# Two-layer transformer trunk with differential attention, latent attention and gated feed-forward

A Trainium2 kernel in Tile, and a series of changes to it. Each change is traced through the code, then its result is given.

The kernel keeps the residual `h` feature-major in SBUF and, per layer, runs four differential heads, four latent-attention heads, the output projection and a gated feed-forward block. Most matmul operands are split, by `split` or by the same two steps written out, into F32R high and low parts, and `mm3` adds three products of them in PSUM. During differential attention the residual survives only as `hh` and `hT`, while its `hpool` slot (tag `h`, one buffer) carries `scr` with the split weights and `kt`; `h` is then rebuilt by `G.tensor_add`. In the attention phases TensorE writes to four PSUM pools, `psS`, `psX`, `psT` and `psV`, ScalarE and VectorE drain them, and Tile derives the waits between these engines from tile accesses and slot releases. SBUF pools stack from both sides of a partition, of which the Trainium skill's page "SBUF — State Buffer" counts about 208 KiB as usable.

## The inputs

The reference program's inputs, by name, type and shape:

~~~text
x: float32 [1, 1024, 1024]
meta_tokens: float32 [16, 1024]
attn_norm: float32 [2, 1024]
w_in: float32 [2, 1024, 1984]
mla_q_a_norm: float32 [2, 256]
w_q_up: float32 [2, 256, 768]
mla_kv_a_norm: float32 [2, 128]
w_kv_up: float32 [2, 128, 1024]
mla_q_norm: float32 [2, 192]
mla_k_norm: float32 [2, 192]
diff_q_norm: float32 [2, 64]
diff_k_norm: float32 [2, 64]
lambda_q1: float32 [2, 64]
lambda_k1: float32 [2, 64]
lambda_q2: float32 [2, 64]
lambda_k2: float32 [2, 64]
diff_subln: float32 [2, 128]
w_o: float32 [2, 1024, 1024]
ffn_norm: float32 [2, 1024]
w_gate_up: float32 [2, 1024, 5632]
w_down: float32 [2, 2816, 1024]
~~~

## The kernel

This version passes the check below.

~~~python
import math
from contextlib import ExitStack
import concourse.bass as bass
import concourse.tile as tile
from concourse import mybir
from concourse._compat import with_exitstack
from concourse.masks import make_identity
F32 = mybir.dt.float32
F32R = mybir.dt.float32r
BF16 = mybir.dt.bfloat16
I32 = mybir.dt.int32
AF = mybir.ActivationFunctionType
ALU = mybir.AluOpType
AX = mybir.AxisListType
PSUM = bass.MemoryType.PSUM
P = 128
D = 1024
NC = D // P
DEPTH = 2
SEQ = 1024
NMETA = 16
T = SEQ + NMETA
NT = 9
EPS = 1e-6
HEADS = 4
HD = 64
NOPE = 128
QRANK = 256
KVRANK = 128
DFF = 2816
NJ = DFF // P
SC_MLA = (NOPE + HD) ** -0.5
SC_DIFF = HD ** -0.5
MAGIC = float(0x5F3759DF)
NEG = -1.0e30
GRP = 2
def tok(t):
    return (0, NMETA) if t == 0 else (NMETA + P * (t - 1), P)
PAIRS = [(0, 272, (0, 1, 2))] + [(16 + 256 * p, 256, (2 * p + 1, 2 * p + 2)) for p in (1, 2, 3)]
def r32(ap):
    return ap.bitcast(F32)
@with_exitstack
def trunk_kernel(ctx: ExitStack, tc: tile.TileContext, x, meta_tokens, attn_norm, w_in, qa_norm, w_q_up,
                 kva_norm, w_kv_up, mq_norm, mk_norm, dq_norm, dk_norm, lq1, lk1, lq2, lk2, subln, w_o,
                 ffn_norm, w_gu, w_down, rope, out):
    nc = tc.nc
    A, V, G, PE = nc.scalar, nc.vector, nc.gpsimd, nc.tensor
    dma = nc.sync.dma_start
    def pool(name, bufs=1, space=None, side=None):
        kw = {"reuse_waits": "tile"}
        if space is not None:
            kw["space"] = space
        if side is not None:
            kw["side"] = side
        return tc.tile_pool(name=name, bufs=bufs, **kw)
    const = ctx.enter_context(pool("const", side="left"))
    hpool = ctx.enter_context(pool("hres", side="left"))
    ident = const.tile([P, P], F32, name="ident")
    make_identity(nc, ident)
    identb = const.tile([P, P], BF16, name="identb")
    G.tensor_copy(identb, ident)
    maskf = const.tile([P, P], F32, name="maskf")
    G.memset(maskf, 0.0)
    G.affine_select(out=maskf, in_=maskf, pattern=[[-1, P]], compare_op=ALU.is_ge, fill=NEG,
                    base=0, channel_multiplier=1)
    maskb = const.tile([P, P], BF16, name="maskb")
    G.tensor_copy(maskb, maskf)
    ones = const.tile([P, 2], F32, name="ones")
    G.memset(ones, 1.0)
    def col(name, src, n):
        t = const.tile([P, n], F32, name=name)
        dma(out=t, in_=src.rearrange("(c p) -> p c", p=P))
        return t
    def acopy(o, i, scale=None):
        if scale is None:
            A.activation(o, i, AF.Copy)
        else:
            A.activation(o, i, AF.Copy, scale=scale)
    def split(hi, lo, src, scale=None):
        acopy(hi, src, scale)
        if scale is None:
            V.tensor_sub(lo, src, r32(hi))
        else:
            V.scalar_tensor_tensor(lo, src, scale, r32(hi), ALU.mult, ALU.subtract)
    def rsqrt(pl, y, m, n, eng=None, tag="rs"):
        eng = eng or V
        t = pl.tile([P, n], F32, tag=tag + "t", name=tag + "t")[:m.shape[0]]
        V.tensor_scalar(t.bitcast(I32), m.bitcast(I32), 1, None, ALU.logical_shift_right)
        V.tensor_scalar(y.bitcast(I32), t.bitcast(I32), -1.0, MAGIC, ALU.mult, ALU.add)
        for _ in range(3):
            eng.tensor_mul(t, y, y)
            if eng is V:
                V.scalar_tensor_tensor(t, t, -0.5, m, ALU.mult, ALU.mult)
                V.scalar_tensor_tensor(y, t, 1.5, y, ALU.add, ALU.mult)
            else:
                eng.tensor_mul(t, t, m)
                eng.tensor_scalar(t, t, -0.5, 1.5, ALU.mult, ALU.add)
                eng.tensor_mul(y, y, t)
    def mm3(ps, pairs, first=True, last=True):
        n = len(pairs)
        for k, (ah, al, bh, bl) in enumerate(pairs):
            PE.matmul(ps, lhsT=ah, rhs=bh, start=first and k == 0, stop=False)
            PE.matmul(ps, lhsT=ah, rhs=bl, start=False, stop=False)
            PE.matmul(ps, lhsT=al, rhs=bh, start=False, stop=last and k == n - 1)
    def token_sums(pl, pp, src, toks, ss, name):
        for t in toks:
            t0, n = tok(t)
            sq = pl.tile([P, NC, P], F32, tag="sq", name=f"sq{name}")
            A.activation(sq[:, :, :n], src[:, :, t0:t0 + n], AF.Square)
            for w in (4, 2, 1):
                V.tensor_add(sq[:, 0:w, :n], sq[:, 0:w, :n], sq[:, w:2 * w, :n])
            pc = pp.tile([P, 512], F32, tag="t", name=f"pc{name}")
            PE.matmul(pc[:n, 0:1], lhsT=sq[:, 0, :n], rhs=ones[:, 0:1], start=True, stop=True)
            V.tensor_copy(ss[:n, t:t + 1], pc[:n, 0:1])
    h = hpool.tile([P, NC, T], F32, tag="h", name="h")
    with pool("xin", bufs=3, side="right") as xp, pool("xps", bufs=4, space=PSUM) as xps:
        for t in range(NT):
            t0, n = tok(t)
            xt = xp.tile([P, D], F32, tag="xt", name="xt")
            dma(out=xt[:n], in_=meta_tokens if t == 0 else x[0, t0 - NMETA:t0 - NMETA + n, :])
            for g in range(2):
                pt = xps.tile([P, 4, P], F32, tag="pt", name="pt")
                for k in range(4):
                    c = 4 * g + k
                    PE.transpose(pt[:, k, :n], xt[:n, c * P:(c + 1) * P], ident[:n, :n])
                if g == 0:
                    acopy(h[:, 0:4, t0:t0 + n], pt[:, :, :n])
                else:
                    V.tensor_copy(h[:, 4:8, t0:t0 + n], pt[:, :, :n])
    for l in range(DEPTH):
        last = l == DEPTH - 1
        lam_init = 0.8 - 0.6 * math.exp(-0.3 * l)
        lctx = ctx.enter_context(ExitStack())
        lp = lctx.enter_context(pool(f"layer{l}", side="left"))
        g_attn = lp.tile([P, NC], F32, name="g_attn")
        dma(out=g_attn, in_=attn_norm[l].rearrange("(c p) -> p c", p=P))
        g_ffn = lp.tile([P, NC], F32, name="g_ffn")
        dma(out=g_ffn, in_=ffn_norm[l].rearrange("(c p) -> p c", p=P))
        g_qa = lp.tile([P, 2], F32, name="g_qa")
        dma(out=g_qa, in_=qa_norm[l].rearrange("(c p) -> p c", p=P))
        g_kva = lp.tile([P, 1], F32, name="g_kva")
        dma(out=g_kva, in_=kva_norm[l].rearrange("(c p) -> p c", p=P))
        g_q = lp.tile([P, 1], F32, name="g_q")
        dma(out=g_q, in_=mq_norm[l, 0:NOPE].rearrange("(c p) -> p c", p=P))
        g_k = lp.tile([P, 1], F32, name="g_k")
        dma(out=g_k, in_=mk_norm[l, 0:NOPE].rearrange("(c p) -> p c", p=P))
        g_qk = lp.tile([P, 1], F32, name="g_qk")
        V.tensor_mul(g_qk, g_q, g_k)
        g_sub = lp.tile([P, 1], F32, name="g_sub")
        dma(out=g_sub, in_=subln[l].rearrange("(c p) -> p c", p=P))
        V.tensor_scalar_mul(g_sub, g_sub, 1.0 - lam_init)
        lam4 = lp.tile([P, 4, HD], F32, name="lam4")
        for k, src in enumerate((lq1, lk1, lq2, lk2)):
            dma(out=lam4[:, k, :], in_=src[l].partition_broadcast(P))
        lamp = lp.tile([P, 2, HD], F32, name="lamp")
        V.tensor_mul(lamp, lam4[:, 0::2, :], lam4[:, 1::2, :])
        lams = lp.tile([P, 2], F32, name="lams")
        V.tensor_reduce(lams, lamp, AX.X, ALU.add)
        A.activation(lams, lams, AF.Exp)
        nlam = lp.tile([P, 1], F32, name="nlam")
        V.tensor_sub(nlam, lams[:, 1:2], lams[:, 0:1])
        V.tensor_scalar_add(nlam, nlam, -lam_init)
        rh = lp.tile([P, NT], F32, name="rh")
        rh2 = lp.tile([P, NT], F32, name="rh2")
        ssh = lp.tile([P, NT], F32, name="ssh")
        G.memset(ssh, 1.0)
        octx = lctx.enter_context(ExitStack())
        oTd = octx.enter_context(pool(f"od{l}", side="right")).tile([P, HEADS, T], F32, name="oTd")
        hsctx = lctx.enter_context(ExitStack())
        hsp = hsctx.enter_context(pool(f"hs{l}", side="left"))
        hh = hsp.tile([P, NC, T], F32R, name="hh")
        hT = hsp.tile([P, NC, T], F32R, name="hl")
        with pool(f"n{l}", bufs=2, side="right") as npl, pool(f"nps{l}", bufs=2, space=PSUM) as nps:
            for pr in PAIRS:
                for t in pr[2]:
                    t0, n = tok(t)
                    token_sums(npl, nps, h, (t,), ssh, "a")
                    acopy(hh[:, :, t0:t0 + n], h[:, :, t0:t0 + n])
                    V.tensor_sub(hT[:, :, t0:t0 + n], h[:, :, t0:t0 + n], r32(hh)[:, :, t0:t0 + n])
            V.tensor_scalar(ssh, ssh, 1.0 / D, EPS, ALU.mult, ALU.add)
            rsqrt(npl, rh, ssh, NT)
            V.tensor_mul(rh2, rh, rh)
        def rope_tables(pl, srcs):
            cs = pl.tile([P, 2, NT, HD], F32, tag="cs", name="cs")
            dma(out=cs, in_=rope)
            res = []
            for i, src in enumerate(srcs):
                gb = pl.tile([P, 2, HD], F32, tag=f"gb{i}", name="gb")
                dma(out=gb[:, 0, :], in_=src.partition_broadcast(P))
                dma(out=gb[:, 1, 0:32], in_=src[32:64].partition_broadcast(P))
                dma(out=gb[:, 1, 32:64], in_=src[0:32].partition_broadcast(P))
                res.append((cs, gb))
            return res
        def make_tables(pl, dst_c, dst_s, src):
            cs, gb = src
            V.tensor_mul(dst_c, cs[:, 0], gb[:, 0:1, :].to_broadcast([P, NT, HD]))
            V.tensor_mul(dst_s, cs[:, 1], gb[:, 1:2, :].to_broadcast([P, NT, HD]))
        psctx = lctx.enter_context(ExitStack())
        psS = psctx.enter_context(pool(f"psS{l}", bufs=2, space=PSUM))
        psX = psctx.enter_context(pool(f"psX{l}", bufs=2, space=PSUM))
        psT = psctx.enter_context(pool(f"psT{l}", bufs=1, space=PSUM))
        psV = psctx.enter_context(pool(f"psV{l}", bufs=1, space=PSUM))
        wk = {}
        def attention_pair(pi, nm, score_mms, sc, vt, oT, nmaps):
            c0, cn, tiles = PAIRS[pi]
            pp, pt_pool = wk["p"], wk["pt"]
            probs = []
            for t in tiles:
                if t == 0 and last:
                    continue
                t0, rows = tok(t)
                nk = t0 + rows
                qo = t0 - c0
                st = []
                if nk <= 512:
                    cuts = [[(0, nk)]]
                elif nk <= 912:
                    a = {528: 272, 656: 400, 784: 400, 912: 400}[nk]
                    cuts = [[(0, a), (a, nk - a)]]
                else:
                    cuts = [[(16, 512), (528, 512)], [(0, 16)]]
                zz = wk["small"].tile([P, 2, 2], F32, tag="zz", name="zz", bufs=4)
                for m in range(nmaps):
                    pm = pp.tile([P, T], F32, tag="pm", name=f"pm{nm}")
                    nb = wk["small"].tile([P, 2], F32, tag="nb", name="nb", bufs=4)
                    ex = []
                    for ti, cut in enumerate(cuts):
                        if ti == 0:
                            s = psS.tile([P, 1024], F32, tag="s", name=f"s{nm}")
                        else:
                            s = psX.tile([P, 512], F32, tag="x", name=f"s{nm}2")
                        base = 512 - cut[0][1] if len(cut) == 2 else 0
                        pos = base
                        for (k0, n) in cut:
                            nn = 192 if 16 < n < 192 else n
                            mms = score_mms(m, qo, rows, k0, nn)
                            diag = k0 + n == nk
                            for i, (a_, b_) in enumerate(mms):
                                if nn == 16:
                                    a_, b_ = r32(a_), r32(b_)
                                PE.matmul(s[:rows, pos:pos + nn], lhsT=a_, rhs=b_, start=i == 0,
                                          stop=(not diag) and i == len(mms) - 1)
                            if diag:
                                PE.matmul(s[:rows, pos + n - rows:pos + n], lhsT=identb[:rows, :rows],
                                          rhs=maskb[:rows, :rows], start=False, stop=True)
                            pos += n
                        V.tensor_reduce(nb[:rows, ti:ti + 1], s[:rows, base:pos], AX.X, ALU.max, negate=True)
                        ex.append((ti, cut[0][0], s, base, pos - base))
                    if len(cuts) == 2:
                        V.tensor_tensor(nb[:rows, 0:1], nb[:rows, 0:1], nb[:rows, 1:2], ALU.min)
                    V.tensor_mul(nb[:rows, 0:1], nb[:rows, 0:1], sc(m, t)[:rows])
                    for (ti, k0, s, base, ln) in ex:
                        A.activation(pm[:rows, k0:k0 + ln], s[:rows, base:base + ln], AF.Exp, bias=nb[:rows, 0:1],
                                     scale=sc(m, t)[:rows], accum_out=zz[:rows, m, ti:ti + 1])
                    probs.append((t, rows, qo, nk, m, pm))
                if len(cuts) == 2:
                    V.tensor_add(zz[:rows, 0:nmaps, 0:1], zz[:rows, 0:nmaps, 0:1], zz[:rows, 0:nmaps, 1:2])
                rz = wk["small"].tile([P, 2], F32, tag="rz", name="rz", bufs=4)
                V.reciprocal(rz[:rows, 0:nmaps], zz[:rows, 0:nmaps, 0])
                if nmaps == 1:
                    pm = probs[-1][5]
                    G.tensor_scalar(pm[:rows, 0:nk], pm[:rows, 0:nk], rz[:rows, 0:1], 1.0, ALU.mult, ALU.mult)
                else:
                    p0, p1 = probs[-2][5], probs[-1][5]
                    G.tensor_scalar(p0[:rows, 0:nk], p0[:rows, 0:nk], rz[:rows, 0:1], 1.0, ALU.mult, ALU.mult)
                    V.tensor_mul(rz[:rows, 1:2], rz[:rows, 1:2], nlam[:rows])
                    V.scalar_tensor_tensor(p0[:rows, 0:nk], p1[:rows, 0:nk], rz[:rows, 1:2], p0[:rows, 0:nk],
                                           ALU.mult, ALU.add)
                    probs.pop()
            po = psV.tile([P, 512], F32, tag="v", name=f"po{nm}")
            q_lo = 0 if (pi > 0 or not last) else NMETA
            ncols = cn - q_lo
            blocks = [(0, NMETA, 0)] + [(NMETA + P * b, P, b + 1) for b in range(2 * pi + 2)]
            groups = [[blocks[0]]] + [blocks[1 + 2 * g:3 + 2 * g] for g in range(pi + 1)]
            if pi == 0:
                groups = [[b] for b in blocks]
            done = 0
            for grp in groups:
                kn = grp[0][1]
                w = ncols if pi == 0 else 256
                pst = psT.tile([P, 512], F32, tag="t", name=f"pt{nm}")
                ph = pt_pool.tile([P, 512], F32R, tag="ph", name=f"ph{nm}")
                pl_ = pt_pool.tile([P, 512], F32R, tag="pl", name=f"pl{nm}")
                cov = []
                for gi, (k0, kn, vi) in enumerate(grp):
                    for (t, rows, qo, nk, m, pm) in probs:
                        o = gi * w + qo - q_lo
                        if k0 < nk:
                            PE.transpose(pst[:kn, o:o + rows], pm[:rows, k0:k0 + kn], ident[:rows, :rows])
                            cov.append((o, rows))
                        else:
                            G.memset(r32(ph)[:kn, o:o + rows], 0.0)
                            G.memset(r32(pl_)[:kn, o:o + rows], 0.0)
                rng = []
                for (o, n) in sorted(cov):
                    if rng and rng[-1][0] + rng[-1][1] == o:
                        rng[-1][1] += n
                    else:
                        rng.append([o, n])
                for (o, n) in rng:
                    split(ph[:kn, o:o + n], pl_[:kn, o:o + n], pst[:kn, o:o + n])
                for gi, (k0, kn, vi) in enumerate(grp):
                    vh, vl = vt[:kn, vi, 0, :], vt[:kn, vi, 1, :]
                    bh, bl = ph[:kn, gi * w:gi * w + ncols], pl_[:kn, gi * w:gi * w + ncols]
                    mm3(po[:, 0:ncols], [(vh, vl, bh, bl)], first=done == 0, last=done == len(blocks) - 1)
                    done += 1
            acopy(oT[:, c0 + q_lo:c0 + cn], po[:, 0:ncols])
        with ExitStack() as dctx:
            tp = dctx.enter_context(pool(f"dtab{l}", side="right"))
            cg = tp.tile([P, NT, 2, HD], F32, name="cg")
            sg = tp.tile([P, NT, 2, HD], F32, name="sg")
            with pool(f"dts{l}", side="right") as tsp:
                tb = rope_tables(tsp, (dq_norm[l], dk_norm[l]))
                for i in range(2):
                    make_tables(tsp, cg[:, :, i, :], sg[:, :, i, :], tb[i])
            wp = dctx.enter_context(pool(f"dw{l}", side="right"))
            kp = dctx.enter_context(pool(f"dk{l}", side="right"))
            qp = dctx.enter_context(pool(f"dq{l}", bufs=2, side="right"))
            xp = dctx.enter_context(pool(f"dx{l}", bufs=2, side="right"))
            wk["small"] = dctx.enter_context(pool(f"dsm{l}", bufs=3, side="right"))
            wk["p"] = dctx.enter_context(pool(f"dp{l}", bufs=5, side="right"))
            wk["pt"] = dctx.enter_context(pool(f"dpt{l}", bufs=2, side="right"))
            sm = wk["small"]
            scr = hpool.tile([P, NC * T], F32R, tag="h", name="scr")
            kt = scr[:, 16 * 384:16 * 384 + 2 * T].rearrange("p (m t) -> p m t", m=2)
            sso = tp.tile([P, HEADS, NT], F32, name="sso")
            G.memset(sso, 1.0)
            for hd in range(HEADS):
                wh, wl = [], []
                cols = [QRANK + KVRANK + HD + 512 * i + P * hd for i in range(3)]
                for cp in range(NC // 2):
                    raw = wp.tile([P, 2, 3, P], F32, tag="raw", name="raw", bufs=3)
                    for i in range(3):
                        dma(out=raw[:, :, i, :], in_=w_in[l, 2 * cp * P:(2 * cp + 2) * P, cols[i]:cols[i] + P]
                            .rearrange("(c p) n -> p c n", p=P))
                    for k in range(2):
                        c = 2 * cp + k
                        a_ = scr[:, c * 384:(c + 1) * 384]
                        b_ = scr[:, (8 + c) * 384:(9 + c) * 384]
                        split(a_, b_, raw[:, k].rearrange("p i n -> p (i n)"), g_attn[:, c:c + 1])
                        wh.append(a_)
                        wl.append(b_)
                vt = kp.tile([P, NT, 2, P], F32R, tag="vt", name="vt", bufs=2)
                for pi, (c0, cn, tiles) in enumerate(PAIRS):
                    nt = len(tiles)
                    ss = sm.tile([P, 3, 4], F32, tag="ss", name="ss")
                    rs = sm.tile([P, 3, 4], F32, tag="rs", name="rs")
                    ys = []
                    if nt == 3:
                        G.memset(ss, 1.0)
                    for ti, t in enumerate(tiles):
                        t0, n = tok(t)
                        px = psX.tile([P, 512], F32, tag="x", name="px")
                        mm3(px[:n, 0:384], [(hh[:, c, t0:t0 + n], hT[:, c, t0:t0 + n], wh[c], wl[c]) for c in range(NC)])
                        acopy(vt[:n, t, 0, :], px[:n, 256:384], rh[:n, t:t + 1])
                        V.scalar_tensor_tensor(vt[:n, t, 1, :], px[:n, 256:384], rh[:n, t:t + 1], r32(vt)[:n, t, 0, :],
                                               ALU.mult, ALU.subtract)
                        sq = xp.tile([P, 256], F32, tag="sq", name="sq")
                        A.activation(sq[:n], px[:n, 0:256], AF.Square)
                        V.tensor_reduce(ss[:n, ti, :], sq[:n].rearrange("p (m d) -> p m d", d=HD), AX.X, ALU.add)
                        y = xp.tile([P, 2, 2, HD], F32, tag="y", name="y", bufs=4)
                        w = xp.tile([P, 2, 2, HD], F32, tag="w", name="w")
                        x4 = px[:n, 0:256].rearrange("p (i m d) -> p i m d", i=2, m=2)
                        V.tensor_mul(y[:n], x4, cg[:n, t, :, None, :].to_broadcast([n, 2, 2, HD]))
                        V.tensor_mul(w[:n, :, :, 0:32], x4[:, :, :, 32:64],
                                     sg[:n, t, :, None, 0:32].to_broadcast([n, 2, 2, 32]))
                        V.tensor_mul(w[:n, :, :, 32:64], x4[:, :, :, 0:32],
                                     sg[:n, t, :, None, 32:64].to_broadcast([n, 2, 2, 32]))
                        G.tensor_add(y[:n], y[:n], w[:n])
                        ys.append(y)
                    r2b = rh2[:, tiles[0]:tiles[0] + nt, None].to_broadcast([P, nt, 4])
                    r1b = rh[:, tiles[0]:tiles[0] + nt, None].to_broadcast([P, nt, 4])
                    V.scalar_tensor_tensor(ss[:, 0:nt], ss[:, 0:nt], 1.0 / HD, r2b, ALU.mult, ALU.mult)
                    V.tensor_scalar_add(ss[:, 0:nt], ss[:, 0:nt], EPS)
                    rsqrt(sm, rs[:, 0:nt].rearrange("p a b -> p (a b)"), ss[:, 0:nt].rearrange("p a b -> p (a b)"), 4 * nt, G)
                    G.tensor_mul(rs[:, 0:nt], rs[:, 0:nt], r1b)
                    scq = sm.tile([P, 3, 2], F32, tag="scq", name="scq")
                    V.tensor_scalar_mul(scq[:, 0:nt], rs[:, 0:nt, 0:2], SC_DIFF)
                    pq = psT.tile([P, 512], F32, tag="t", name="pq")
                    for ti, t in enumerate(tiles):
                        t0, n = tok(t)
                        PE.transpose(pq[:, t0 - c0:t0 - c0 + n], ys[ti][:n, 0].rearrange("p m d -> p (m d)"), ident[:n, :n])
                    qt = qp.tile([P, 4, 272], F32R, tag="qt", name="qt")
                    for m in range(2):
                        s_ = slice(64 * m, 64 * m + 64)
                        for d_ in (slice(0, 64), slice(64, 128)):
                            acopy(qt[d_, 2 * m, 0:cn], pq[s_, 0:cn])
                        for d_ in (slice(0, 64), slice(64, 128)):
                            V.tensor_sub(qt[d_, 2 * m + 1, 0:cn], pq[s_, 0:cn], r32(qt)[d_, 2 * m, 0:cn])
                    pk = psT.tile([P, 512], F32, tag="t", name="pk")
                    for ti, t in enumerate(tiles):
                        t0, n = tok(t)
                        for m in range(2):
                            V.tensor_scalar_mul(ys[ti][:n, 1, m, :], ys[ti][:n, 1, m, :], rs[:n, ti, 2 + m:3 + m])
                        PE.transpose(pk[:, t0 - c0:t0 - c0 + n], ys[ti][:n, 1].rearrange("p m d -> p (m d)"), ident[:n, :n])
                    for m in range(2):
                        s_ = slice(64 * m, 64 * m + 64)
                        d_ = slice(64 - 64 * m, 128 - 64 * m)
                        acopy(kt[s_, m, c0:c0 + cn], pk[s_, 0:cn])
                        V.tensor_sub(kt[d_, m, c0:c0 + cn], pk[s_, 0:cn], r32(kt)[s_, m, c0:c0 + cn])
                    def score_mms(m, qo, rows, k0, n, qt=qt, kt=kt):
                        return [(qt[:, 2 * m + i, qo:qo + rows], kt[:, m, k0:k0 + n]) for i in range(2)]
                    def sc(m, t, scq=scq, tiles=tiles):
                        ti = t - tiles[0]
                        return scq[:, ti, :] if m is None else scq[:, ti, m:m + 1]
                    attention_pair(pi, "d", score_mms, sc, vt, oTd[:, hd], 2)
                    q_lo = NMETA if (last and pi == 0) else 0
                    sqo = xp.tile([P, 272], F32, tag="sqo", name="sqo")
                    A.activation(sqo[:, q_lo:cn], oTd[:, hd, c0 + q_lo:c0 + cn], AF.Square)
                    pc = psT.tile([P, 512], F32, tag="t", name="pc")
                    for ti, t in enumerate(tiles):
                        if t == 0 and last:
                            continue
                        t0, n = tok(t)
                        PE.matmul(pc[:n, ti:ti + 1], lhsT=sqo[:, t0 - c0:t0 - c0 + n], rhs=ones[:, 0:1], start=True, stop=True)
                    for ti, t in enumerate(tiles):
                        if t == 0 and not last:
                            V.tensor_copy(sso[:NMETA, hd, 0:1], pc[:NMETA, 0:1])
                    o_ = nt - 2
                    V.tensor_copy(sso[:, hd, tiles[o_]:tiles[o_] + 2], pc[:, o_:o_ + 2])
            ssf = sso.rearrange("p h t -> p (h t)")
            V.tensor_scalar(ssf, ssf, 1.0 / P, EPS, ALU.mult, ALU.add)
            rso = tp.tile([P, HEADS * NT], F32, name="rso")
            rsqrt(sm, rso, ssf, HEADS * NT)
            pr_ = psT.tile([P, 512], F32, tag="t", name="pr_")
            PE.transpose(pr_[:HEADS * NT, 0:P], rso, ident)
            rrow = tp.tile([HEADS * NT, P], F32, name="rrow")
            V.tensor_copy(rrow, pr_[:HEADS * NT, 0:P])
            for hd in range(HEADS):
                for (c0, cn, tiles) in PAIRS:
                    pb = psX.tile([P, 512], F32, tag="x", name="pb")
                    for t in tiles:
                        if t == 0 and last:
                            continue
                        t0, n = tok(t)
                        j = hd * NT + t
                        PE.matmul(pb[:, t0 - c0:t0 - c0 + n], lhsT=ident[:HEADS * NT, j:j + 1].to_broadcast([HEADS * NT, P]),
                                  rhs=rrow[:, 0:n], start=True, stop=True)
                    q_lo = NMETA if (last and c0 == 0) else 0
                    o_ = oTd[:, hd, c0 + q_lo:c0 + cn]
                    V.scalar_tensor_tensor(o_, o_, g_sub[:, 0:1], pb[:, q_lo:cn], ALU.mult, ALU.mult)
        with ExitStack() as mctx:
            oTm = octx.enter_context(pool(f"om{l}", side="right")).tile([P, HEADS, T], F32, name="oTm")
            cp_ = mctx.enter_context(pool(f"mc{l}", side="right"))
            ch = cp_.tile([P, 3, T], F32R, name="ch")
            cl = cp_.tile([P, 3, T], F32R, name="cl")
            kr = cp_.tile([P, NT, HD], F32, name="kr")
            fc = cp_.tile([P, NT, 3], F32, name="fc")
            fc2 = cp_.tile([P, NT, 3], F32, name="fc2")
            ssc = cp_.tile([P, NT, 3], F32, name="ssc")
            cg = cp_.tile([P, NT, 2, HD], F32, name="cg")
            sg = cp_.tile([P, NT, 2, HD], F32, name="sg")
            G.memset(ssc, 1.0)
            with ExitStack() as actx:
                with pool(f"mts{l}", side="right") as tsp:
                    tb = rope_tables(tsp, (mq_norm[l, NOPE:NOPE + HD], mk_norm[l, NOPE:NOPE + HD]))
                    for i in range(2):
                        make_tables(tsp, cg[:, :, i, :], sg[:, :, i, :], tb[i])
                ap_ = actx.enter_context(pool(f"ma{l}", bufs=2, side="right"))
                wh, wl = [], []
                AW = QRANK + KVRANK + HD
                for c in range(NC):
                    raw = ap_.tile([P, AW], F32, tag="raw", name="rawa", bufs=3)
                    dma(out=raw, in_=w_in[l, c * P:(c + 1) * P, 0:AW])
                    a_ = ap_.tile([P, AW], F32R, tag="wh", name="wha", bufs=8)
                    b_ = ap_.tile([P, AW], F32R, tag="wl", name="wla", bufs=8)
                    split(a_, b_, raw, g_attn[:, c:c + 1])
                    wh.append(a_)
                    wl.append(b_)
                for t in range(NT):
                    t0, n = tok(t)
                    px = psX.tile([P, 512], F32, tag="x", name="pa")
                    mm3(px[:n, 0:AW], [(hh[:, c, t0:t0 + n], hT[:, c, t0:t0 + n], wh[c], wl[c]) for c in range(NC)])
                    cx = ap_.tile([P, AW], F32, tag="cx", name="cx", bufs=1)
                    acopy(cx[:n], px[:n, 0:AW])
                    sq = ap_.tile([P, QRANK], F32, tag="sqc", name="sqc", bufs=1)
                    for i, (a_, b_) in enumerate(((0, QRANK), (QRANK, QRANK + KVRANK), (QRANK + KVRANK, AW))):
                        A.activation(sq[:n, 0:b_ - a_], px[:n, a_:b_], AF.Square, accum_out=ssc[:n, t, i:i + 1])
                    w = ap_.tile([P, HD], F32, tag="wr", name="wr")
                    xr = px[:n, QRANK + KVRANK:AW]
                    V.tensor_mul(kr[:n, t, :], xr, cg[:n, t, 1, :])
                    V.tensor_mul(w[:n, 0:32], xr[:, 32:64], sg[:n, t, 1, 0:32])
                    V.tensor_mul(w[:n, 32:64], xr[:, 0:32], sg[:n, t, 1, 32:64])
                    V.tensor_add(kr[:n, t, :], kr[:n, t, :], w[:n])
                    pt = psT.tile([P, 512], F32, tag="t", name="pct")
                    p3 = pt[:, 0:384].rearrange("p (c n) -> p c n", c=3)
                    for c in range(3):
                        PE.transpose(p3[:, c, :n], cx[:n, c * P:(c + 1) * P], ident[:n, :n])
                    split(ch[:, :, t0:t0 + n], cl[:, :, t0:t0 + n], p3[:, :, :n])
                r2b = rh2[:, :, None].to_broadcast([P, NT, 3])
                r1b = rh[:, :, None].to_broadcast([P, NT, 3])
                V.tensor_mul(ssc, ssc, r2b)
                m3 = cp_.tile([P, NT, 3], F32, name="m3")
                V.tensor_scalar(m3[:, :, 0:1], ssc[:, :, 0:1], 1.0 / QRANK, EPS, ALU.mult, ALU.add)
                V.tensor_scalar(m3[:, :, 1:3], ssc[:, :, 1:3], 1.0 / KVRANK, EPS, ALU.mult, ALU.add)
                rsqrt(cp_, fc.rearrange("p a b -> p (a b)"), m3.rearrange("p a b -> p (a b)"), NT * 3)
                V.tensor_mul(fc, fc, r1b)
                V.tensor_mul(fc2, fc, fc)
            h = hpool.tile([P, NC, T], F32, tag="h", name="h")
            for c in range(NC):
                G.tensor_add(h[:, c, :], r32(hh)[:, c, :], r32(hT)[:, c, :])
            hsctx.close()
            wp = mctx.enter_context(pool(f"mw{l}", bufs=2, side="right"))
            kp = mctx.enter_context(pool(f"mk{l}", side="right"))
            qp = mctx.enter_context(pool(f"mq{l}", bufs=2, side="right"))
            xp = mctx.enter_context(pool(f"mx{l}", bufs=2, side="right"))
            wk["small"] = mctx.enter_context(pool(f"msm{l}", bufs=3, side="right"))
            wk["p"] = mctx.enter_context(pool(f"mp{l}", bufs=5, side="right"))
            wk["pt"] = mctx.enter_context(pool(f"mpt{l}", bufs=2, side="right"))
            sm = wk["small"]
            QW = NOPE + HD
            for hd in range(HEADS):
                rq = wp.tile([P, 2, QW], F32, tag="rq", name="rq")
                dma(out=rq, in_=w_q_up[l, :, hd * QW:(hd + 1) * QW].rearrange("(c p) n -> p c n", p=P))
                rkv = wp.tile([P, 2 * P], F32, tag="rkv", name="rkv")
                dma(out=rkv, in_=w_kv_up[l, :, hd * 256:(hd + 1) * 256])
                qh = wp.tile([P, 2, QW], F32R, tag="qh", name="qh")
                ql = wp.tile([P, 2, QW], F32R, tag="ql", name="ql")
                for c in range(2):
                    split(qh[:, c], ql[:, c], rq[:, c], g_qa[:, c:c + 1])
                kvh = wp.tile([P, 256], F32R, tag="kvh", name="kvh")
                kvl = wp.tile([P, 256], F32R, tag="kvl", name="kvl")
                split(kvh, kvl, rkv, g_kva[:, 0:1])
                kt = kp.tile([P, 3, T], F32R, tag="kt", name="mkt", bufs=1)
                vt = kp.tile([P, NT, 2, P], F32R, tag="vt", name="mvt", bufs=2)
                for pi, (c0, cn, tiles) in enumerate(PAIRS):
                    nt = len(tiles)
                    ss = sm.tile([P, 3, 2], F32, tag="ss", name="mss")
                    rs = sm.tile([P, 3, 2], F32, tag="rs", name="mrs")
                    if nt == 3:
                        G.memset(ss, 1.0)
                    ys = []
                    for ti, t in enumerate(tiles):
                        t0, n = tok(t)
                        px = psX.tile([P, 512], F32, tag="x", name="pu")
                        mm3(px[:n, 0:QW], [(ch[:, c, t0:t0 + n], cl[:, c, t0:t0 + n], qh[:, c], ql[:, c]) for c in range(2)])
                        mm3(px[:n, 256:512], [(ch[:, 2, t0:t0 + n], cl[:, 2, t0:t0 + n], kvh, kvl)])
                        fkv = fc[:n, t, 1:2]
                        acopy(vt[:n, t, 0, :], px[:n, 384:512], fkv)
                        V.scalar_tensor_tensor(vt[:n, t, 1, :], px[:n, 384:512], fkv, r32(vt)[:n, t, 0, :],
                                               ALU.mult, ALU.subtract)
                        sq = xp.tile([P, QW], F32, tag="sq", name="msq")
                        A.activation(sq[:n], px[:n, 0:QW], AF.Square, accum_out=ss[:n, ti, 0:1])
                        A.activation(sq[:n, 0:NOPE], px[:n, 256:384], AF.Square, accum_out=ss[:n, ti, 1:2])
                        y = xp.tile([P, 384], F32, tag="y", name="my", bufs=4)
                        V.tensor_copy(y[:n, 0:NOPE], px[:n, 0:NOPE])
                        V.tensor_copy(y[:n, 256:384], px[:n, 256:384])
                        w = xp.tile([P, HD], F32, tag="w", name="mw")
                        xr = px[:n, NOPE:QW]
                        V.tensor_mul(y[:n, 128:192], xr, cg[:n, t, 0, :])
                        V.tensor_mul(w[:n, 0:32], xr[:, 32:64], sg[:n, t, 0, 0:32])
                        V.tensor_mul(w[:n, 32:64], xr[:, 0:32], sg[:n, t, 0, 32:64])
                        G.tensor_add(y[:n, 128:192], y[:n, 128:192], w[:n])
                        ys.append(y)
                    ts_ = slice(tiles[0], tiles[0] + nt)
                    ssv = ss[:, 0:nt]
                    V.tensor_mul(ssv, ssv, fc2[:, ts_, 0:2])
                    V.tensor_add(ssv[:, :, 1:2], ssv[:, :, 1:2], ssc[:, ts_, 2:3])
                    V.tensor_scalar(ssv, ssv, 1.0 / QW, EPS, ALU.mult, ALU.add)
                    rsqrt(sm, rs[:, 0:nt].rearrange("p a b -> p (a b)"), ssv.rearrange("p a b -> p (a b)"), 2 * nt, G)
                    scq = sm.tile([P, 3, 1], F32, tag="scq", name="mscq")
                    V.scalar_tensor_tensor(scq[:, 0:nt], rs[:, 0:nt, 0:1], SC_MLA, fc[:, ts_, 0:1], ALU.mult, ALU.mult)
                    kf = sm.tile([P, 3, 2], F32, tag="kf", name="kf")
                    V.tensor_mul(kf[:, 0:nt, 0:1], rs[:, 0:nt, 1:2], fc[:, ts_, 1:2])
                    V.tensor_mul(kf[:, 0:nt, 1:2], rs[:, 0:nt, 1:2], rh[:, ts_, None])
                    qt = qp.tile([P, 4, 272], F32R, tag="qt", name="mqt")
                    pq = psT.tile([P, 512], F32, tag="t", name="mpq")
                    for ti, t in enumerate(tiles):
                        t0, n = tok(t)
                        PE.transpose(pq[:, t0 - c0:t0 - c0 + n], ys[ti][:n, 0:128], ident[:n, :n])
                    split(qt[:, 0, 0:cn], qt[:, 1, 0:cn], pq[:, 0:cn], g_qk[:, 0:1])
                    pk = psT.tile([P, 512], F32, tag="t", name="mpk")
                    for ti, t in enumerate(tiles):
                        t0, n = tok(t)
                        V.tensor_scalar_mul(ys[ti][:n, 256:384], ys[ti][:n, 256:384], kf[:n, ti, 0:1])
                        V.tensor_scalar_mul(ys[ti][:n, 192:256], kr[:n, t, :], kf[:n, ti, 1:2])
                        PE.transpose(pk[:, t0 - c0:t0 - c0 + n], ys[ti][:n, 256:384], ident[:n, :n])
                    split(kt[:, 0, c0:c0 + cn], kt[:, 1, c0:c0 + cn], pk[:, 0:cn])
                    pr_ = psT.tile([P, 512], F32, tag="t", name="mpr")
                    for ti, t in enumerate(tiles):
                        t0, n = tok(t)
                        PE.transpose(pr_[:, t0 - c0:t0 - c0 + n], ys[ti][:n, 128:256], ident[:n, :n])
                    a_, b_ = slice(0, 64), slice(64, 128)
                    for d_ in (a_, b_):
                        acopy(qt[d_, 2, 0:cn], pr_[a_, 0:cn])
                    for d_ in (a_, b_):
                        V.tensor_sub(qt[d_, 3, 0:cn], pr_[a_, 0:cn], r32(qt)[d_, 2, 0:cn])
                    acopy(kt[b_, 2, c0:c0 + cn], pr_[b_, 0:cn])
                    V.tensor_sub(kt[a_, 2, c0:c0 + cn], pr_[b_, 0:cn], r32(kt)[b_, 2, c0:c0 + cn])
                    def score_mms(m, qo, rows, k0, n, qt=qt, kt=kt):
                        q_ = [qt[:, i, qo:qo + rows] for i in range(4)]
                        k_ = [kt[:, i, k0:k0 + n] for i in range(3)]
                        return [(q_[0], k_[0]), (q_[0], k_[1]), (q_[1], k_[0]), (q_[2], k_[2]), (q_[3], k_[2])]
                    def sc(m, t, scq=scq, tiles=tiles):
                        return scq[:, t - tiles[0], :]
                    attention_pair(pi, "m", score_mms, sc, vt, oTm[:, hd], 1)
        psctx.close()
        CHK = [(16, 512), (528, 512)] if last else [(0, 400), (400, 384), (784, 256)]
        TCH = [(1, 2, 3, 4), (5, 6, 7, 8)] if last else [(0, 1, 2, 3), (4, 5, 6), (7, 8)]
        fctx = lctx.enter_context(ExitStack())
        fp = fctx.enter_context(pool(f"hn{l}", side="left"))
        nh = fp.tile([P, NC, T], F32R, name="nh")
        nl = fp.tile([P, NC, T], F32R, name="nl")
        ssf = fp.tile([P, NT], F32, name="ssf")
        rf = fp.tile([P, NT], F32, name="rf")
        G.memset(ssf, 1.0)
        toks = range(1, NT) if last else range(NT)
        with ExitStack() as pctx:
            wo = pctx.enter_context(pool(f"wo{l}", side="right"))
            pso = pctx.enter_context(pool(f"pso{l}", bufs=6, space=PSUM))
            for k in range(NC):
                o_ = oTm[:, k] if k < HEADS else oTd[:, k - HEADS]
                split(nh[:, k, CHK[0][0]:T], nl[:, k, CHK[0][0]:T], o_[:, CHK[0][0]:T])
            for c in range(NC):
                raw = wo.tile([P, NC, P], F32, tag="raw", name="rawo", bufs=2)
                dma(out=raw, in_=w_o[l, :, c * P:(c + 1) * P].rearrange("(k p) n -> p k n", p=P))
                a_ = wo.tile([P, NC, P], F32R, tag="wh", name="woh", bufs=2)
                b_ = wo.tile([P, NC, P], F32R, tag="wl", name="wol", bufs=2)
                split(a_, b_, raw)
                for (s0, n) in CHK:
                    po = pso.tile([P, 512], F32, tag="o", name="poo")
                    mm3(po[:, 0:n], [(a_[:, k], b_[:, k], nh[:, k, s0:s0 + n], nl[:, k, s0:s0 + n]) for k in range(NC)])
                    V.tensor_add(h[:, c, s0:s0 + n], h[:, c, s0:s0 + n], po[:, 0:n])
        octx.close()
        with ExitStack() as nctx:
            npl = nctx.enter_context(pool(f"fn{l}", bufs=2, side="right"))
            nps = nctx.enter_context(pool(f"fnps{l}", bufs=2, space=PSUM))
            token_sums(npl, nps, h, toks, ssf, "f")
            V.tensor_scalar(ssf, ssf, 1.0 / D, EPS, ALU.mult, ALU.add)
            rsqrt(npl, rf, ssf, NT)
            pr_ = nps.tile([P, 512], F32, tag="t", name="prf")
            PE.transpose(pr_[:NT, 0:P], rf, ident)
            rrow = npl.tile([NT, P], F32, tag="rrow", name="rrowf", bufs=1)
            V.tensor_copy(rrow, pr_[:NT, 0:P])
            for (s0, n), tl in zip(CHK, TCH):
                pb = nps.tile([P, 512], F32, tag="b", name="pbf")
                for t in tl:
                    t0, m = tok(t)
                    PE.matmul(pb[:, t0 - s0:t0 - s0 + m], lhsT=ident[:NT, t:t + 1].to_broadcast([NT, P]), rhs=rrow[:, 0:m],
                              start=True, stop=True)
                for c in range(NC):
                    hn = npl.tile([P, 512], F32, tag="hn", name="hn")
                    V.scalar_tensor_tensor(hn[:, 0:n], h[:, c, s0:s0 + n], g_ffn[:, c:c + 1], pb[:, 0:n], ALU.mult, ALU.mult)
                    split(nh[:, c, s0:s0 + n], nl[:, c, s0:s0 + n], hn[:, 0:n])
        with ExitStack() as gctx:
            wp = gctx.enter_context(pool(f"fw{l}", bufs=2, side="right"))
            dp = gctx.enter_context(pool(f"fd{l}", bufs=3, side="right"))
            ap_ = gctx.enter_context(pool(f"fa{l}", bufs=3, side="right"))
            tp = gctx.enter_context(pool(f"ft{l}", bufs=2, side="right"))
            psg = gctx.enter_context(pool(f"psg{l}", bufs=2, space=PSUM))
            psd = gctx.enter_context(pool(f"psd{l}", bufs=4, space=PSUM))
            for j0 in range(0, NJ, GRP):
                js = range(j0, min(j0 + GRP, NJ))
                act, dw = [], []
                for j in js:
                    raw = wp.tile([P, NC, 2, P], F32, tag="raw", name="rawg")
                    for i in range(2):
                        dma(out=raw[:, :, i, :], in_=w_gu[l, :, i * DFF + j * P:i * DFF + (j + 1) * P]
                            .rearrange("(c p) n -> p c n", p=P))
                    gh = wp.tile([P, NC, 2, P], F32R, tag="gh", name="gh")
                    gl = wp.tile([P, NC, 2, P], F32R, tag="gl", name="gl")
                    split(gh, gl, raw)
                    rd = wp.tile([P, D], F32, tag="rd", name="rd", bufs=1)
                    dma(out=rd, in_=w_down[l, j * P:(j + 1) * P, :])
                    dh = dp.tile([P, D], F32R, tag="dh", name="dh")
                    dl = dp.tile([P, D], F32R, tag="dl", name="dl")
                    split(dh, dl, rd)
                    dw.append((dh, dl))
                    ah = ap_.tile([P, T], F32R, tag="ah", name="ah")
                    al = ap_.tile([P, T], F32R, tag="al", name="al")
                    act.append((ah, al))
                    for (s0, n) in CHK:
                        pgu = []
                        for i in range(2):
                            pg = psg.tile([P, 512], F32, tag=f"g{i}", name=f"pg{i}")
                            mm3(pg[:, 0:n], [(gh[:, c, i], gl[:, c, i], nh[:, c, s0:s0 + n], nl[:, c, s0:s0 + n])
                                             for c in range(NC)])
                            pgu.append(pg)
                        sl = tp.tile([P, 512], F32, tag="sl", name="sl")
                        A.activation(sl[:, 0:n], pgu[0][:, 0:n], AF.Silu)
                        V.tensor_mul(sl[:, 0:n], sl[:, 0:n], pgu[1][:, 0:n])
                        split(ah[:, s0:s0 + n], al[:, s0:s0 + n], sl[:, 0:n])
                final = j0 + GRP >= NJ
                order = ([(c, k) for k in CHK for c in range(NC)] if final else
                         [(c, k) for c in range(NC) for k in CHK])
                for c, (s0, n) in order:
                    pd = psd.tile([P, 512], F32, tag="d", name="pd")
                    mm3(pd[:, 0:n], [(dh[:, c * P:(c + 1) * P], dl[:, c * P:(c + 1) * P], ah[:, s0:s0 + n], al[:, s0:s0 + n])
                                     for (dh, dl), (ah, al) in zip(dw, act)])
                    V.tensor_add(h[:, c, s0:s0 + n], h[:, c, s0:s0 + n], pd[:, 0:n])
        fctx.close()
        lctx.close()
    with pool("yout", bufs=3, side="right") as yp, pool("yps", bufs=4, space=PSUM) as yps:
        for t in range(1, NT):
            t0, n = tok(t)
            yt = yp.tile([P, D], F32, tag="yt", name="yt")
            for g in range(2):
                pt = yps.tile([P, 4, P], F32, tag="pt", name="py")
                for k in range(4):
                    PE.transpose(pt[:, k, :], h[:, 4 * g + k, t0:t0 + n], ident)
                if g == 0:
                    acopy(yt[:, 0:512], pt.rearrange("p a b -> p (a b)"))
                else:
                    V.tensor_copy(yt[:, 512:1024], pt.rearrange("p a b -> p (a b)"))
            dma(out=out[0, t0 - NMETA:t0 - NMETA + n, :], in_=yt)
_INS = ['x', 'meta_tokens', 'attn_norm', 'w_in', 'mla_q_a_norm', 'w_q_up', 'mla_kv_a_norm', 'w_kv_up', 'mla_q_norm',
        'mla_k_norm', 'diff_q_norm', 'diff_k_norm', 'lambda_q1', 'lambda_k1', 'lambda_q2', 'lambda_k2', 'diff_subln',
        'w_o', 'ffn_norm', 'w_gate_up', 'w_down']
_OUTS = [((1, SEQ, D), 'float32')]
def _rope_table():
    import numpy as np
    e = np.arange(0, HD, 2, dtype=np.float32) / np.float32(HD)
    inv = (np.float32(1) / np.power(10000.0, e.astype(np.float64)).astype(np.float32)).astype(np.float32)
    ang = (np.arange(T, dtype=np.float32)[:, None] * inv[None]).astype(np.float32).astype(np.float64)
    c, s = np.cos(ang).astype(np.float32), np.sin(ang).astype(np.float32)
    full = np.stack([np.concatenate([c, c], 1), np.concatenate([-s, s], 1)])
    res = np.zeros((P, 2, NT, HD), np.float32)
    for t in range(NT):
        t0, n = tok(t)
        res[:n, :, t, :] = full[:, t0:t0 + n, :].transpose(1, 0, 2)
    return res
def kernel(**inputs):
    import numpy as _np
    import concourse.bacc as _bacc
    import concourse.tile as _tile
    from concourse import mybir as _mybir
    from concourse.bass_utils import run_bass_kernel_spmd as _run
    nc = _bacc.Bacc("TRN2", target_bir_lowering=False, num_devices=1)
    arrays, args = {}, []
    feeds = [(name, inputs[name]) for name in _INS] + [('rope', _rope_table())]
    for name, arr in feeds:
        a = _np.ascontiguousarray(arr)
        arrays[f"in_{name}_dram"] = a
        args.append(nc.dram_tensor(f"in_{name}_dram", a.shape, _mybir.dt.from_np(a.dtype), kind="ExternalInput").ap())
    for i, (shape, dtype) in enumerate(_OUTS):
        dt = _mybir.dt.from_np(_np.dtype(dtype))
        args.append(nc.dram_tensor(f"out_{i}_dram", shape, dt, kind="ExternalOutput").ap())
    with _tile.TileContext(nc) as tc:
        trunk_kernel(tc, *args)
    r = _run(nc, [arrays], core_ids=[0])
    got = tuple(r.results[0][f"out_{i}_dram"] for i in range(len(_OUTS)))
    return got[0]
~~~

## The check

Each version is built for the chip and then run in the instruction-level simulator with its race detector on. The run must end, and the outputs must be finite and agree with the reference within bounds. A version can fail by a data race (a PSUM bank conflict among them), a semaphore race, a deadlock, NaN or inf, wrong values, a read of memory that it has not written, or a refusal by the build. The simulator fills memory that was never written with NaN and refuses most reads of bytes that still belong to an earlier tile. Tile gives a tile its slot at its first write; tiles of one tag take their slots in the order in which the code first writes them, while other ready work may be reordered; a deadlock over slots is found when the kernel is built.

## Change 1, to the kernel above

~~~diff
--- before.py
+++ after.py
@@ -112,7 +112,8 @@
             pc = pp.tile([P, 512], F32, tag="t", name=f"pc{name}")
             PE.matmul(pc[:n, 0:1], lhsT=sq[:, 0, :n], rhs=ones[:, 0:1], start=True, stop=True)
             V.tensor_copy(ss[:n, t:t + 1], pc[:n, 0:1])
-    h = hpool.tile([P, NC, T], F32, tag="h", name="h")
+    hT = hpool.tile([P, NC, T], F32R, name="hT")
+    h = r32(hT)
     with pool("xin", bufs=3, side="right") as xp, pool("xps", bufs=4, space=PSUM) as xps:
         for t in range(NT):
             t0, n = tok(t)
@@ -335,11 +336,12 @@
                             .rearrange("(c p) n -> p c n", p=P))
                     for k in range(2):
                         c = 2 * cp + k
-                        a_ = scr[:, c * 384:(c + 1) * 384]
-                        b_ = scr[:, (8 + c) * 384:(9 + c) * 384]
+                        a_ = wp.tile([P, 384], F32R, tag="wh", name="wh", bufs=8)
+                        b_ = wp.tile([P, 384], F32R, tag="wl", name="wl", bufs=8)
                         split(a_, b_, raw[:, k].rearrange("p i n -> p (i n)"), g_attn[:, c:c + 1])
                         wh.append(a_)
                         wl.append(b_)
+                kt = kp.tile([P, 2, T], F32R, tag="kt", name="kt", bufs=1)
                 vt = kp.tile([P, NT, 2, P], F32R, tag="vt", name="vt", bufs=2)
                 for pi, (c0, cn, tiles) in enumerate(PAIRS):
                     nt = len(tiles)
~~~

The change puts the first residual `h` in an F32R tile `hT` viewed as F32, and gives the differential-attention weights and `kt` tiles in `wp` and `kp` in place of slices of `scr`. Two things are to be checked: whether every later read of `h` reaches the tile holding the current residual, and whether all pools open together in that phase fit in an SBUF partition.

`h = r32(hT)` binds `h` to a view of the `hpool` tile. The later `hT = hsp.tile([P, NC, T], F32R, name="hl")` rebinds only the Python name `hT`, so `token_sums` and the `hh` and `hT` copies of layer 0 still read that view. The MLA phase rebinds `h` to `hpool.tile([P, NC, T], F32, tag="h", name="h")` and fills it from `hh` and `hT`. Every read reaches the current residual.

The new tile does not carry `tag="h"`, while `scr` and the later `h` do. `hres` therefore holds two tags of 8 x 1040 x 4 = 33280 bytes, 65 KiB. Beside it stand `const` 1.5, `layer0` 2, `hs0` 65, `od0` 16.25 and `dtab0` 9.8. `dw0` has three `raw` of 3 KiB and sixteen weight tiles of 1.5 KiB, 33 in all.

That makes 192.6 of 208 KiB and leaves 15.4. `dk0` is opened next with two `vt` of 9 KiB and one `kt` of 8.1, which is 26.1 KiB. It cannot be placed.

Verdict: the build refuses it.

Result: the version was refused by the build.

~~~text
ValueError: Not enough space for pool "dk0" with 26.125 kb per partition, max_allocated=0 in MemoryType.SB. There was 15.25 kb per partition left
  Pool allocated at kernel.py:318
  line 741, in kernel: trunk_kernel(tc, *args)
~~~

## Change 2, to the kernel above

~~~diff
--- before.py
+++ after.py
@@ -471,9 +471,9 @@
                     t0, n = tok(t)
                     px = psX.tile([P, 512], F32, tag="x", name="pa")
                     mm3(px[:n, 0:AW], [(hh[:, c, t0:t0 + n], hT[:, c, t0:t0 + n], wh[c], wl[c]) for c in range(NC)])
-                    cx = ap_.tile([P, AW], F32, tag="cx", name="cx", bufs=1)
+                    cx = ap_.tile([P, AW], F32, tag="cx", name="cx")
                     acopy(cx[:n], px[:n, 0:AW])
-                    sq = ap_.tile([P, QRANK], F32, tag="sqc", name="sqc", bufs=1)
+                    sq = ap_.tile([P, QRANK], F32, tag="sqc", name="sqc")
                     for i, (a_, b_) in enumerate(((0, QRANK), (QRANK, QRANK + KVRANK), (QRANK + KVRANK, AW))):
                         A.activation(sq[:n, 0:b_ - a_], px[:n, a_:b_], AF.Square, accum_out=ssc[:n, t, i:i + 1])
                     w = ap_.tile([P, HD], F32, tag="wr", name="wr")
@@ -496,9 +496,8 @@
                 rsqrt(cp_, fc.rearrange("p a b -> p (a b)"), m3.rearrange("p a b -> p (a b)"), NT * 3)
                 V.tensor_mul(fc, fc, r1b)
                 V.tensor_mul(fc2, fc, fc)
-            h = hpool.tile([P, NC, T], F32, tag="h", name="h")
             for c in range(NC):
-                G.tensor_add(h[:, c, :], r32(hh)[:, c, :], r32(hT)[:, c, :])
+                G.tensor_add(h[:, c, :], r32(hh)[:, c, :], h[:, c, :])
             hsctx.close()
             wp = mctx.enter_context(pool(f"mw{l}", bufs=2, side="right"))
             kp = mctx.enter_context(pool(f"mk{l}", side="right"))
~~~

The change gives `cx` and `sq` the pool default of two buffers, and rebuilds the residual in place from `hh` and the existing `h` instead of from `hh` and `hT` into a new tile. Two things are to be checked: whether `ma{l}` with the added buffers fits in SBUF, and whether `G.tensor_add` yields the residual from bytes `h` still owns after `scr` is written.

With two buffers each, `ma0` holds three `raw`, eight `wh`, eight `wl` and two `cx` of 448 x 4 = 1792 bytes, two `sqc` of 1024 and two `wr` of 256: 40192 bytes, 39.25 KiB. Open with it are `const` 1.5, `hres` 32.5, `layer0` 2, `hs0` 65, `od0` and `om0` at 16.25 each, and `mc0` 36.25 with `ch`, `cl`, `kr`, `cg`, `sg` and the small tables. `mts0` has closed. The sum is 169.8 of 208 KiB, so 38.2 remain and `ma0` does not fit.

The second place is faulty too. `scr` needs the single slot of tag `h`. `h` now keeps it through the projection's `V.tensor_add(h[:, c, s0:s0 + n], h[:, c, s0:s0 + n], po[:, 0:n])`; that `po` needs `oTd`, and `oTd` needs matmuls on `scr`. One slot closes the circle. The sum `hh + h` would also be about twice the residual. Pools are laid out while the kernel is traced, and slots are dealt when the TileContext exits, so the missing space is met first.

Verdict: the build refuses it.

Result: the version was refused by the build.

~~~text
ValueError: Not enough space for pool "ma0" with 39.25 kb per partition, max_allocated=0 in MemoryType.SB. There was 38.0625 kb per partition left
  Pool allocated at kernel.py:459
  line 738, in kernel: trunk_kernel(tc, *args)
~~~

## Change 3, to the kernel above

~~~diff
--- before.py
+++ after.py
@@ -340,6 +340,7 @@
                         split(a_, b_, raw[:, k].rearrange("p i n -> p (i n)"), g_attn[:, c:c + 1])
                         wh.append(a_)
                         wl.append(b_)
+                kt = kp.tile([P, 2, T], F32R, tag="kt", name="kt", bufs=1)
                 vt = kp.tile([P, NT, 2, P], F32R, tag="vt", name="vt", bufs=2)
                 for pi, (c0, cn, tiles) in enumerate(PAIRS):
                     nt = len(tiles)
@@ -452,6 +453,7 @@
             sg = cp_.tile([P, NT, 2, HD], F32, name="sg")
             G.memset(ssc, 1.0)
             with ExitStack() as actx:
+                ap_ = actx.enter_context(pool(f"ma{l}", bufs=2, side="right"))
                 with pool(f"mts{l}", side="right") as tsp:
                     tb = rope_tables(tsp, (mq_norm[l, NOPE:NOPE + HD], mk_norm[l, NOPE:NOPE + HD]))
                     for i in range(2):
~~~

The change gives differential attention's `kt` its own tile in `kp`, and opens a pool `ma{l}` before `mts{l}` while keeping the later line that opens `ma{l}`. Two things are to be checked: whether the SBUF pools open during differential attention have room for the added `kt`, and whether two pools named `ma{l}` can be open at once with all tiles taken from the second.

`kt` as a tile of `kp` takes 2 x 1040 x 4 = 8320 bytes, so `dk0` holds 18 KiB of `vt` and 8.1 of `kt`. Before the differential pools, `const` 1.5, `hres` 32.5, `layer0` 2, `hs0` 65 and `od0` 16.25 occupy 117.3 KiB. Then `dtab0` 9.8, `dw0` 9, `dk0` 26.1, `dq0` 8.5, `dx0` 10.1, `dsm0` 1.3 and `dp0` 20.3 raise this to 202.5.

`dpt0` comes last, with two `ph` and two `pl` of 512 x 4 bytes, 8 KiB together. Only about 5.5 of 208 KiB are left, so the phase lacks room and `dpt0` cannot be placed.

The first `ap_ = actx.enter_context(pool(f"ma{l}", bufs=2, side="right"))` yields a pool from which no tile is taken, because the second such line rebinds `ap_` before `raw`, `wh` and `wl` are allocated. The extra pool therefore adds no bytes. Both are opened inside `mctx`, after `dctx` has closed, so `dpt0` of layer 0 is reached before either.

Verdict: the build refuses it.

Result: the version was refused by the build.

~~~text
ValueError: Not enough space for pool "dpt0" with 8 kb per partition, max_allocated=0 in MemoryType.SB. There was 5.375 kb per partition left
  Pool allocated at kernel.py:322
  line 741, in kernel: trunk_kernel(tc, *args)
~~~

## Change 4, to the kernel above

~~~diff
--- before.py
+++ after.py
@@ -335,8 +335,8 @@
                             .rearrange("(c p) n -> p c n", p=P))
                     for k in range(2):
                         c = 2 * cp + k
-                        a_ = scr[:, c * 384:(c + 1) * 384]
-                        b_ = scr[:, (8 + c) * 384:(9 + c) * 384]
+                        a_ = wp.tile([P, 384], F32R, tag="wh", name="wh", bufs=8)
+                        b_ = wp.tile([P, 384], F32R, tag="wl", name="wl", bufs=8)
                         split(a_, b_, raw[:, k].rearrange("p i n -> p (i n)"), g_attn[:, c:c + 1])
                         wh.append(a_)
                         wl.append(b_)
@@ -452,28 +452,30 @@
             sg = cp_.tile([P, NT, 2, HD], F32, name="sg")
             G.memset(ssc, 1.0)
             with ExitStack() as actx:
+                ap_ = actx.enter_context(pool(f"ma{l}", bufs=2, side="right"))
                 with pool(f"mts{l}", side="right") as tsp:
                     tb = rope_tables(tsp, (mq_norm[l, NOPE:NOPE + HD], mk_norm[l, NOPE:NOPE + HD]))
                     for i in range(2):
                         make_tables(tsp, cg[:, :, i, :], sg[:, :, i, :], tb[i])
-                ap_ = actx.enter_context(pool(f"ma{l}", bufs=2, side="right"))
                 wh, wl = [], []
                 AW = QRANK + KVRANK + HD
-                for c in range(NC):
-                    raw = ap_.tile([P, AW], F32, tag="raw", name="rawa", bufs=3)
-                    dma(out=raw, in_=w_in[l, c * P:(c + 1) * P, 0:AW])
-                    a_ = ap_.tile([P, AW], F32R, tag="wh", name="wha", bufs=8)
-                    b_ = ap_.tile([P, AW], F32R, tag="wl", name="wla", bufs=8)
-                    split(a_, b_, raw, g_attn[:, c:c + 1])
-                    wh.append(a_)
-                    wl.append(b_)
+                for cp in range(NC // 2):
+                    raw = ap_.tile([P, 2, AW], F32, tag="raw", name="rawa", bufs=3)
+                    dma(out=raw, in_=w_in[l, 2 * cp * P:(2 * cp + 2) * P, 0:AW].rearrange("(c p) n -> p c n", p=P))
+                    for k in range(2):
+                        c = 2 * cp + k
+                        a_ = ap_.tile([P, AW], F32R, tag="wh", name="wha", bufs=8)
+                        b_ = ap_.tile([P, AW], F32R, tag="wl", name="wla", bufs=8)
+                        split(a_, b_, raw[:, k], g_attn[:, c:c + 1])
+                        wh.append(a_)
+                        wl.append(b_)
                 for t in range(NT):
                     t0, n = tok(t)
                     px = psX.tile([P, 512], F32, tag="x", name="pa")
                     mm3(px[:n, 0:AW], [(hh[:, c, t0:t0 + n], hT[:, c, t0:t0 + n], wh[c], wl[c]) for c in range(NC)])
-                    cx = ap_.tile([P, AW], F32, tag="cx", name="cx", bufs=1)
+                    cx = ap_.tile([P, AW], F32, tag="cx", name="cx")
                     acopy(cx[:n], px[:n, 0:AW])
-                    sq = ap_.tile([P, QRANK], F32, tag="sqc", name="sqc", bufs=1)
+                    sq = ap_.tile([P, QRANK], F32, tag="sqc", name="sqc")
                     for i, (a_, b_) in enumerate(((0, QRANK), (QRANK, QRANK + KVRANK), (QRANK + KVRANK, AW))):
                         A.activation(sq[:n, 0:b_ - a_], px[:n, a_:b_], AF.Square, accum_out=ssc[:n, t, i:i + 1])
                     w = ap_.tile([P, HD], F32, tag="wr", name="wr")
~~~

The change moves the differential weights from `scr` into `wp` tiles, opens `ma{l}` before `mts{l}`, loads the MLA input weights two chunks at a time, and double-buffers `cx` and `sq`. Two things are to be checked: whether `dw{l}` with eight `wh` and eight `wl` buffers fits beside the pools open with it, and whether the enlarged `ma{l}` fits beside its own.

The sixteen `wh` and `wl` buffers are 384 x 4 = 1536 bytes each, 24 KiB, so `dw0` grows from 9 to 33 KiB. `scr` still holds `kt` in the slot of tag `h`, and `hres` stays at 32.5. With `const` 1.5, `layer0` 2, `hs0` 65 and `od0` 16.25 the base is 117.3 KiB. `dtab0` 9.8, `dw0` 33, `dk0` 18, `dq0` 8.5, `dx0` 10.1 and `dsm0` 1.3 bring it to 198.0.

`dw0` itself can be placed, but about 10 of 208 KiB remain for `dp0`, whose five `pm` of 4160 bytes need 20.3. The build stops at that pool, with `dpt0` not yet reached.

`ma0` is a second fault. Three `raw` of 3584 bytes, sixteen weight tiles and two `cx` of 1792, two `sqc` of 1024 and two `wr` of 256 make 44.5 KiB. Beside it `const`, `hres`, `layer0`, `hs0`, `od0`, `om0` and `mc0` take 169.8, leaving 38.2. It is opened in `actx`, after `dctx` closes, so `dp0` is met first.

Verdict: the build refuses it.

Result: the version was refused by the build.

~~~text
ValueError: Not enough space for pool "dp0" with 20.3125 kb per partition, max_allocated=0 in MemoryType.SB. There was 9.8125 kb per partition left
  Pool allocated at kernel.py:321
  line 741, in kernel: trunk_kernel(tc, *args)
~~~

## Change 5, to the kernel above

~~~diff
--- before.py
+++ after.py
@@ -232,7 +232,9 @@
                         base = 512 - cut[0][1] if len(cut) == 2 else 0
                         pos = base
                         for (k0, n) in cut:
-                            nn = 192 if 16 < n < 192 else n
+                            nn = n
+                            if t != 0 and n < 192:
+                                nn = 192
                             mms = score_mms(m, qo, rows, k0, nn)
                             diag = k0 + n == nk
                             for i, (a_, b_) in enumerate(mms):
~~~

The change widens to 192 columns every score matmul cut narrower than that when `t != 0`, so the 16-column cut of the last tile is widened too and keeps its F32R operands. Two things are to be checked: whether all 192 `kt` columns read from `k0` are already written, and whether the max and `Exp` over `s` cover only the cut's own `n` columns.

`cuts` yields pieces under 192 columns only at `t` = 0 (16), `t` = 1 (144) and `t` = 8 (the cut `(0, 16)`). The first keeps 16 and the second was widened already, so only the last changes: `k0` = 0 and `nn` = 192 read `kt` columns 0 to 191. Pair 0 of the same head writes columns 0 to 271 on all partitions: `kt[s_, m, c0:c0 + cn]` and `kt[d_, m, c0:c0 + cn]` fill both halves, and MLA fills planes 0 and 1 whole and plane 2 by halves. Tile `t` = 8 belongs to pair 3, later in the code, so Tile makes its matmuls wait for those writes.

That cut stands alone, so `base` is 0 and the matmuls write `s` columns 0 to 191, 768 bytes inside one 2 KiB bank. `pos += n` adds 16; the reduce and `Exp` take 16 columns and nothing reads the rest. `diag` compares 16 with 1040, so no mask is added and the last score matmul carries the stop. The operands are the F32R parts that every wide cut uses.

Verdict: it passes the check.

Result: the version passed the check.
